# A change to a kernel

A Trainium2 kernel in raw Bass. Each change is traced through the code before it is run; then its result is given, and at the end why.

## The inputs

From the reference program:

~~~python
D_MODEL = 1024
BATCH = 1
SEQ = 2048
DEPTH = 1
DEC_BATCH = 8
DEC_SEQ = 1
PAST_LEN = 4096
PAGE_SIZE = 128
GLA_HEADS = 4
GLA_DV = D_MODEL // 2 // GLA_HEADS
GLA_DK = GLA_DV // 2
GLA_WIDTH = GLA_HEADS * GLA_DV
GLA_KWIDTH = GLA_HEADS * GLA_DK
GLA_RANK = 16
GLA_TAU = 16.0
GLA_CHUNK = 64
SWA_HEADS = 8
SWA_HD = 64
SWA_KV_HEADS = 2
SWA_GROUP = SWA_HEADS // SWA_KV_HEADS
SWA_WIDTH = SWA_HEADS * SWA_HD
SWA_KVWIDTH = SWA_KV_HEADS * SWA_HD
WINDOW = 128
MIX_WIDTH = GLA_WIDTH + SWA_WIDTH
EPS = 1e-6
NEG_INF = -1e30
SPLITS = (GLA_KWIDTH, GLA_KWIDTH, GLA_WIDTH, GLA_WIDTH, GLA_RANK,
          SWA_WIDTH, SWA_KVWIDTH, SWA_KVWIDTH, SWA_WIDTH)
IN_WIDTH = sum(SPLITS)
SPLIT_POINTS = [int(o) for o in np.cumsum(SPLITS)[:-1]]
kernel_name = "hymba_gla_swa_sink_step"
_drawn_inputs = setup_inputs
def setup_inputs(seed: int = 0) -> dict:
    key = jax.random.key(seed)
    ks = jax.random.split(key, 16)
    w_buf = min(WINDOW, PAST_LEN)
    f32 = jnp.float32
    return {
        "x_prompt": jax.random.normal(ks[0], (BATCH, SEQ, D_MODEL), f32),
        "x_sample": jax.random.normal(ks[1], (DEC_BATCH, DEC_SEQ, D_MODEL), f32),
        "state_gla": 0.5 * jax.random.normal(ks[2], (DEPTH, DEC_BATCH, GLA_HEADS, GLA_DK, GLA_DV), f32),
        "cache_win_k": jax.random.normal(ks[3], (DEPTH, DEC_BATCH, w_buf, SWA_KV_HEADS, SWA_HD), f32),
        "cache_win_v": jax.random.normal(ks[4], (DEPTH, DEC_BATCH, w_buf, SWA_KV_HEADS, SWA_HD), f32),
        "norm_in": 1.0 + 0.01 * jax.random.normal(ks[5], (DEPTH, D_MODEL), f32),
        "w_in": jax.random.normal(ks[6], (DEPTH, D_MODEL, IN_WIDTH), f32) * D_MODEL ** -0.5,
        "w_gate_up": jax.random.normal(ks[7], (DEPTH, GLA_RANK, GLA_KWIDTH), f32) * GLA_RANK ** -0.5,
        "b_gate": 0.1 * jax.random.normal(ks[8], (DEPTH, GLA_KWIDTH), f32),
        "gla_norm": 1.0 + 0.01 * jax.random.normal(ks[9], (DEPTH, GLA_DV), f32),
        "attn_sinks": 0.5 * jax.random.normal(ks[10], (DEPTH, SWA_HEADS), f32),
        "w_out": jax.random.normal(ks[11], (DEPTH, MIX_WIDTH, D_MODEL), f32) * MIX_WIDTH ** -0.5,
        "norm_f": 1.0 + 0.01 * jax.random.normal(ks[12], (D_MODEL,), f32),
    }
def setup_inputs(seed=0):
    import zlib
    import numpy as np
    out = dict(_drawn_inputs(seed))
    spreads = {}
    factors = {'norm_in': 3.645, 'gla_norm': 40.334, 'attn_sinks': 64.0, 'norm_f': 33.31}
    for name, (base, spread) in spreads.items():
        noise = np.random.default_rng([zlib.crc32(name.encode()), seed]).standard_normal(out[name].shape)
        drawn = base * np.exp(spread * noise) if base else spread * noise
        out[name] = __import__('jax').numpy.asarray(drawn.astype(out[name].dtype))
    for name, factor in factors.items():
        out[name] = (out[name] * factor).astype(out[name].dtype)
    return out
~~~

## The kernel

This version passes the check below. Parts that the changes do not touch are left out, as marked.

~~~python
from contextlib import ExitStack
import concourse.bass as bass
from concourse import mybir
F32 = mybir.dt.float32
F16 = mybir.dt.float16
BF16 = mybir.dt.bfloat16
I32 = mybir.dt.int32
ALU = mybir.AluOpType
ACT = mybir.ActivationFunctionType
AX = mybir.AxisListType
P = 128
D = 1024
DT = D // P
SEQ = 2048
NT = SEQ // P
NS = 8
EPS = 1e-6
TAU = 16.0
HG, DK, DV = 4, 64, 128
FT = HG * DK // P
KVH, GRP, HD = 2, 4, 64
RANK = 16
STACK = 64 + RANK
GROUPS = [("gqk", 512), ("sq", 512), ("sklow", 272), ("gv", 512), ("gg", 512), ("sg", 512)]
COL = {}
_c = 0
for _name, _n in GROUPS:
    COL[_name] = _c
    _c += _n
IN_W = _c
OUT_GROUPS = 2
NG = len(GROUPS) + OUT_GROUPS
# ... lines 33 to 44 left out
PREP = [2, 0, 1, 3, 4, 5, 6, 7]
# ... lines 46 to 67 left out
class Events:
    def __init__(self, sem, names):
        self.sem, self.names = sem, names
    def at(self, name, t):
        return t.n * len(self.names) + (self.names.index(name) + 1)
    def wait(self, eng, name, t):
        if not (t.static and t.off < 0):
            eng.wait_ge(self.sem, self.at(name, t))
class Ring:
    def __init__(self, banks, full, freed, filled):
        self.banks, self.full, self.freed = banks, full, freed
# ... lines 79 to 85 left out
    def bank(self, name, t):
        return self.banks[self.place[name, t.n] % 2]
    def wait_full(self, eng, name, t):
        eng.wait_ge(self.full, self.place[name, t.n] + 1)
    def wait_freed(self, eng, name, t):
        who, rank = self.release[name, t.n]
        eng.wait_ge(self.freed[who], rank)
# ... lines 93 to 99 left out
def bcast(ap, axis, n):
    ap = ap.unsqueeze(axis)
    shape = list(ap.shape)
    shape[axis] = n
    return ap.broadcast_to(shape)
def hymba_step_kernel(nc, xT_d, xq_d, xsT_d, xs_d, w_d, gin_d, gout_d, wgu_d, bg_d, sink_d, normf_d, normfT_d,
                      state_d, kcT_d, vc_d, sinks_s_d, ident_d, tri_d, lvl_d, leafscan_d, band_d, older_d, window_d,
                      y_d, ys_d, Sp_d, kp_d, vp_d, Ss_d, ksT_d, vs_d):
    with ExitStack() as ctx:
        def sb(name, shape, dt=F32):
            return ctx.enter_context(nc.sbuf_tensor(name, shape, dt))
        def sem(name):
            return ctx.enter_context(nc.semaphore(name))
        w_region = sb("w_in_hi_lo", [P, DT * IN_W])
        w_half = w_region[:, :].bitcast(F16).rearrange("p (s d c) -> p s d c", s=2, d=DT)
        w_hi, w_lo = w_half[:, 0], w_half[:, 1]
# ... lines 116 to 123 stand in the diff
        gk = sb("gla_k", [P, 2, FT, P])
        gv = sb("gla_v", [P, 2, HG * DV])
        q16 = sb("win_q_hi_lo", [P, 2, 2, GRP, P], F16)
        k16 = sb("win_k_hi_lo", [P, 2, 2, 2 * P], F16)
# ... lines 128 to 146 left out
        gates = part(D)
        PT = part(2 * 2 * 2 * P).bitcast(F16).rearrange("p (s m l h c) -> p s m l h c", s=2, m=2, l=2, h=2)
        assert at[0] == 4096
        EX = part(8 * FT * P).rearrange("p (s f c) -> p s f c", s=8, f=FT)
# ... lines 151 to 188 left out
        inv = sb("inv_scale", [P, NG])
# ... lines 190 to 196 left out
        isc = sb("row_unscale", [P, 2])
# ... lines 198 to 223 left out
        pj_filled = [(u, n, reader[u]) for u, n in (
            ("bc", 0), ("sklow", 0), ("bc", 1), ("gqk", 0), ("sq", 0), ("sklow", 1), ("gv", 0), ("gqk", 1), ("sq", 1),
            ("gv", 1), ("gg", 0), ("sg", 0), ("gg", 1), ("sg", 1), ("bc", 2), ("gqk", 2), ("bc", 3))]
        for n in range(1, NT - 1):
# ... lines 228 to 237 stand in the diff
                           "s0", "s1", "s2", "s3", "leaf0", "leaf1", "L1", "L2", "y0", "y1")
                        if on_pe(n) or u not in ("leaf0", "leaf1")])
        tr_filled = []
        for n in range(NT):
# ... lines 242 to 261 left out
        act_u = Events(sem("act_norm"), ["ssq", "ln", "exp", "hi"])
        dve_u = Events(sem("dve_norm"), ["ms", "n0", "n1", "rstd", "diag", "lo"])
        act_g = Events(sem("act_gla"), ["az", "ez", "l1", "leaf", "E"])
        dve_g = Events(sem("dve_gla"), ["mz", "la", "lc", "scan", "D", "leaf", "Q", "QF", "L16"])
        pool_g = Events(sem("pool_gla"), ["leaf", "D"])
        pool_w = Events(sem("pool_win"), ["gs"])
        win_kept = Events(sem("window_kept"), ["win"])
        dve_w = Events(sem("dve_win"), ["m0", "m1", "m2", "m3", "esi", "den", "rden"])
        act_w = Events(sem("act_win"), ["p0", "p1", "p2", "p3", "es"])
        act_q = Events(sem("act_query_hi"), ["qh"])
        dve_k = Events(sem("dve_key_hi"), ["kh", "gh"])
        act_p = Events(sem("act_probs_hi"), ["h0", "h1", "h2", "h3"])
        dve_p = Events(sem("dve_probs"), ["k0", "k1", "k2", "k3"])
        dve_v = Events(sem("dve_values"), ["vd", "vh", "vl"])
# ... lines 276 to 279 left out
        pe_pv = Events(sem("pe_pv"), ["pv0", "pv1", "pv2", "pv3"])
        pe_o = Events(sem("pe_gla_out"), ["o"])
        dve_o = Events(sem("dve_out"), ["sg", "amw", "oms", "on0", "on1", "orstd", "gg", "am", "amc", "rsc", "rscs", "gsc0",
                                        "gsc1", "isc"])
        dve_f = Events(sem("dve_final"), ["hms", "hn0", "hn1", "hr", "y"])
        act_o = Events(sem("act_out"), ["oss", "oln", "oexp", "hi0", "hi1", "hss", "hln", "hexp"])
        kT_in = sem("sample_keys_in")
# ... lines 287 to 300 stand in the diff
            return w_region[:, w_at[0] - n:w_at[0]]
        s_states_at = [xq[:, :].rearrange("p (b f c) -> p b f c", b=NS // 2, f=FT),
                       xT[:, :, :].rearrange("p d c -> p (d c)").rearrange("p (b f c) -> p b f c", b=NS // 2, f=FT)]
        s_early = u_hi[:, 1].rearrange("p d c -> p (d c)").bitcast(F32)
# ... lines 305 to 309 left out
        s_km = [m.rearrange("p (b c) -> p b c", b=2)[0:NS] for m in (
            u_lo[:, 1].rearrange("p d c -> p (d c)").bitcast(F32),
            q16[:, 0].rearrange("p l f c -> p (l f c)").bitcast(F32),
            wpart(2 * HG * DK), wpart(2 * HG * DK))]
        s_qs = wpart(NS * (NS * 8 + 8))
        s_p = wpart(P)[0:NS * 8]
        s_st = wpart(8)[0:NS * 8]
# ... lines 317 to 324 stand in the diff
        s_on = wpart(7 * NS * HG).rearrange("p (s c) -> p s c", s=7)
        s_am = wpart(6 * NS).rearrange("p (s b) -> p s b", s=6)
        s_hn = wpart(6 * NS).rearrange("p (s b) -> p s b", s=6)
        s_sink = sb("sample_sinks", [NS * 8, 2])
# ... lines 329 to 331 left out
        def after(eng, step):
            who, name = step.split("_")
            smp[who].wait(eng, name, Tile(0))
# ... lines 335 to 372 left out
        def _(sp):
            def load_xT(t):
                n = t.tokens
                if not (t.static and t.off < 1):
                    dve_u.wait(sp, "lo", t + -1)
# ... lines 378 to 494 left out
        def _(pe):
            def split_product(out, terms, start=True, stop=True):
                last = len(terms) - 1
                for i, (a_hi, a_lo, b_hi, b_lo) in enumerate(terms):
                    nc.tensor.matmul(out, a_hi, b_hi, start=start and i == 0, stop=False)
                    nc.tensor.matmul(out, a_hi, b_lo, start=False, stop=False)
                    mm = nc.tensor.matmul(out, a_lo, b_hi, start=False, stop=stop and i == last)
                return mm
# ... lines 503 to 508 left out
            def features(t, bank, at_, c0, ntile, step=P):
                n = t.tokens
                for f in range(ntile):
                    c = c0 + f * P
                    mm = split_product(bank[:, at_ + f * step:at_ + f * step + n],
                                       [(w_hi[:, d, c:c + P], w_lo[:, d, c:c + P],
                                         u_hi[:, t.p, d, 0:n], u_lo[:, t.p, d, 0:n]) for d in range(DT)])
                return mm
# ... lines 517 to 553 left out
            def proj(t, name, d1=DT, between={}):
# ... lines 555 to 670 left out
            def gla_out(t):
# ... lines 672 to 696 left out
            def turn_out(t, g):
# ... lines 698 to 705 left out
                tp.then_inc(tr.full, 1)
            def out_proj(t, g, d0=0, d1=DT):
# ... lines 708 to 722 left out
                if d1 == DT:
                    mm.then_inc(at_ring.full, 1)
            S = Tile(NT)
            def s_begin(name):
                pj.wait_free(pe, name, S)
                return pj.bank(name, S)
            def s_turn_low():
                bank = s_begin("low")
                pj.wait_freed(pe, "sklow", S)
                nc.tensor.transpose(bank[0:RANK, 0:NS], glow[:, :], ident[0:NS, 0:NS]).then_inc(pj.full, 1)
            def s_gate_up():
                bank = s_begin("z")
                pj.wait_freed(pe, "low", S)
                for f in range(FT):
                    mm = nc.tensor.matmul(bank[:, f * NS:f * NS + NS], wgu[0:RANK, f * P:f * P + P], glT[:, :],
                                          start=True, stop=True)
                mm.then_inc(pj.full, 1)
            def s_turn_keys():
# ... lines 741 to 744 left out
                tp.then_inc(pj.full, 1)
            def s_scores():
                bank = s_begin("sc")
                pj.wait_freed(pe, "sq", S)
                after(pe, "dve_kT")
                for b in range(NS):
                    mm = nc.tensor.matmul(bank[0:NS * 8, 0:P], s_qs[:, NS * 8 * b:NS * 8 * (b + 1)], s_kT[:, b, :],
                                          start=b == 0, stop=b == NS - 1)
                mm.then_inc(pj.full, 1)
            def s_outer(r):
                bank = s_begin(f"kv{r}")
                after(pe, f"pool_km{r}")
                pe.wait_ge(s_gv_taken, 1)
                for b in range(2):
                    for h in range(HG):
                        c, o = (2 * b + h // 2) * DV, DK * (h % 2)
                        mm = nc.tensor.matmul(bank[o:o + DK, c:c + DV], s_km[r][:, b, h * DK:h * DK + DK],
                                              gv[0:NS, S.p, h * DV:h * DV + DV], start=True, stop=True)
                mm.then_inc(pj.full, 1)
            def s_turn_probs():
                bank = s_begin("pT")
                after(pe, "dve_pn")
                nc.tensor.transpose(bank[:, 0:NS * 8], s_p, ident[0:NS * 8, 0:NS * 8]).then_inc(pj.full, 1)
            def s_values():
                bank = s_begin("pv")
                pj.wait_freed(pe, "pT", S)
                pe.wait_ge(v_in, 48)
# ... lines 772 to 782 stand in the diff
                mm = rows(S, accG, 0, COL["gv"], 512, d0, d1)
                if d1 == DT:
                    mm.then_inc(s_gv_full, 1)
            def s_gla_out(b0, b1):
                bank = pj.bank("o", S)
                if b0 == 0:
                    s_begin("o")
                    pj.wait_freed(pe, "kv3", S)
# ... lines 791 to 796 left out
                if b1 == NS:
                    mm.then_inc(pj.full, 1)
            def s_sum(name, step, src):
                bank = s_begin(name)
# ... lines 801 to 815 stand in the diff
                nc.tensor.matmul(accS[:, 0:2 * P], idle[:, 0:P], idle, start=True, stop=True)
            pe.wait_ge(ones_set, 1)
            gain_sum()
# ... lines 819 to 842 left out
            def body(t):
                nxt = t + 1
# ... lines 845 to 883 left out
                if early:
# ... lines 885 to 890 left out
                    out_proj(t, 0, 5)
                    out_proj(t, 1)
                    proj(t + 2, "gqk")
                    bc(t + 3)
# ... lines 895 to 956 stand in the diff
            def square_rows(t):
                n, s = t.tokens, xst[0:t.tokens, t.p]
                act.wait_ge(xq_in, (t.n + 1) * 16)
                nc.scalar.activation(xq[0:n, :], xq[0:n, :], ACT.Square, accum_out=s[:, 0:1]).then_inc(act_u.sem, 1)
            def norm_rows(t):
# ... lines 962 to 965 left out
                nc.scalar.activation(s[:, 3:4], s[:, 2:3], ACT.Exp, scale=-0.5).then_inc(act_u.sem, 1)
            def split_u(t):
# ... lines 968 to 971 left out
                nc.scalar.copy(u_hi[:, t.p, :, 0:n], xT[:, :, 0:n]).then_inc(act_u.sem, 1)
            def take_qk(t):
# ... lines 974 to 977 left out
                nc.scalar.activation(gk[:, t.p, :, 0:n], bank[:, 2:4, 0:n], ACT.Identity,
                                     scale=inv[:, 0:1]).then_inc(pj.freed["act"], 1)
            def take_sq(t):
                n = t.tokens
                pj.wait_full(act, "sq", t)
                bank = pj.bank("sq", t)[:, :].rearrange("p (f c) -> p f c", f=4)
                if t.sample:
# ... lines 985 to 990 left out
                    q.then_inc(pj.freed["act"], 1)
                else:
                    nc.scalar.activation(q16[:, t.p, 0], bank, ACT.Identity, scale=V_UNIT).then_inc(act_q.sem, 1)
            def take_gate(t, g):
# ... lines 995 to 1003 left out
                nc.scalar.activation(gates[0:n, g * 512:g * 512 + 512], pj.bank(name, t)[0:n, :], ACT.Silu,
                                     scale=inv[0:n, 4 + g:5 + g]).then_inc(pj.freed["act"], 1)
            def take_gv(t):
                pj.wait_full(act, "gv", t)
                nc.scalar.activation(gv[:, t.p, :], pj.bank("gv", t)[:, :], ACT.Identity, scale=inv[:, 3:4]
                                     ).then_inc(pj.freed["act"], 1)
            def take_low(t):
                tr.wait_full(act, "glT", t)
                nc.scalar.copy(glT16[:, :], tr.bank("glT", t).bitcast(F16)[0:STACK, 0:P]).then_inc(tr.freed["act"], 1)
            def first_take_low():
                act.wait_ge(low_turned, 1)
                nc.scalar.copy(glT16[:, :], accS[:, :].bitcast(F16)[0:STACK, 0:P]).then_inc(low_taken, 1)
            def log_gate(t):
# ... lines 1017 to 1022 left out
                nc.scalar.activation(EX[:, 1], EX[:, 1], ACT.Exp, scale=-1.0).then_inc(act_g.sem, 1)
# ... lines 1024 to 1042 left out
            def probs_hi(t, u):
# ... lines 1044 to 1048 left out
                nc.scalar.activation(PT[:, u % 2, 0, 0], tr.bank(f"pt{u}", t)[:, 0:2 * P].rearrange(
                    "p (h c) -> p h c", h=2), ACT.Identity, scale=P_TOP).then_inc(act_p.sem, 1)
# ... lines 1051 to 1059 left out
            def take_kst(t):
                tr.wait_full(act, "KST", t)
                nc.scalar.copy(KST[:, :], tr.bank("KST", t)[:, 0:2 * P]).then_inc(tr.freed["act"], 1)
            def head_norm(t):
# ... lines 1064 to 1072 left out
                nc.scalar.activation(ost[0:n, 3, :], ost[0:n, 2, :], ACT.Exp, scale=-0.5).then_inc(act_o.sem, 1)
            def take_out(t, g):
                n = t.tokens
                tr.wait_full(act, f"og{g}", t)
                bank = tr.bank(f"og{g}", t)[:, :].rearrange("p (f c) -> p f c", f=4)
                nc.scalar.copy(ogT_hi[:, 4 * g:4 * g + 4, 0:n], bank[:, :, 0:n]).then_inc(act_o.sem, 1)
            def split_out(t):
                dve_o.wait(act, "rscs", t)
# ... lines 1081 to 1089 left out
            def final_root(t):
# ... lines 1091 to 1094 left out
                nc.scalar.activation(hst[0:n, 3:4], hst[0:n, 2:3], ACT.Exp, scale=-0.5).then_inc(act_o.sem, 1)
            def hi_w(i):
# ... lines 1097 to 1099 left out
                src, hi = staged(i), w_slice(PREP[i], w_hi, wo_hi)
# ... lines 1101 to 1104 left out
            def s_step(out, x, fn, **kw):
                nc.scalar.activation(out, x, fn, **kw).then_inc(smp["act"].sem, 1)
            def s_take_gv():
                act.wait_ge(s_gv_full, 1)
                nc.scalar.activation(gv[0:NS, S.p, :], accG[0:NS, :], ACT.Identity, scale=inv[0:NS, 3:4]
                                     ).then_inc(s_gv_taken, 1)
            def s_take_kt():
                pj.wait_full(act, "kt", S)
                nc.scalar.copy(s_kt, pj.bank("kt", S)[0:NS, 0:HG * DK]).then_inc(pj.freed["act"], 1)
            def s_take_kv():
                pj.wait_full(act, "sklow", S)
                bank = pj.bank("sklow", S)
                nc.scalar.activation(glow[:, :], bank[0:NS, 2 * P:2 * P + RANK], ACT.Identity, scale=inv[0:NS, 2:3])
                nc.scalar.activation(s_knew[:, :], bank[:, 0:NS], ACT.Identity, scale=inv[:, 2:3])
                nc.scalar.activation(s_vnew, bank[0:NS, P:2 * P], ACT.Identity, scale=inv[0:NS, 2:3]
                                     ).then_inc(pj.freed["act"], 1)
            def s_low():
# ... lines 1122 to 1132 stand in the diff
                s_step(s_z[:, 1], s_z[:, 0], ACT.Abs)
                after(act, "act_az")
                s_step(s_z[:, 1], s_z[:, 1], ACT.Exp, scale=-1.0)
                after(act, "act_ez")
                s_step(s_z[:, 1], s_z[:, 1], ACT.Ln, bias=1.0)
# ... lines 1138 to 1140 left out
            def s_probs():
                after(act, "dve_nm")
                s_step(s_st[:, 3:4], s_sink[:, 0:1], ACT.Exp, bias=s_st[:, 1:2])
                nc.scalar.activation(s_p, pj.bank("sc", S)[0:NS * 8, 0:P], ACT.Exp, bias=s_st[:, 1:2],
                                     accum_out=s_st[:, 4:5]).then_inc(pj.freed["act"], 1)
# ... lines 1146 to 1173 left out
            def body(t):
                nxt = t + 1
# ... lines 1176 to 1228 left out
                    final_square(t)
                    take_qk(t + 2)
                else:
                    take_qk(t + 2)
# ... lines 1233 to 1264 stand in the diff
            s_rsqrt(s_hn[:, 1, :], s_hn[:, 2, :], s_hn[:, 3, :], "hs", ["hln"])
        @block.vector
        def _(dve):
            V = nc.vector
# ... lines 1269 to 1277 left out
            def mean_square(t):
                s = xst[0:t.tokens, t.p]
                act_u.wait(dve, "ssq", t)
                V.tensor_scalar(s[:, 1:2], s[:, 0:1], 1.0 / D, EPS, ALU.mult, ALU.add).then_inc(dve_u.sem, 1)
# ... lines 1282 to 1288 left out
            def scale_u(t):
# ... lines 1290 to 1295 left out
                u.then_inc(pj.freed["dve"], 1)
            def split_u(t):
                n = t.tokens
                act_u.wait(dve, "hi", t)
                V.tensor_tensor(u_lo[:, t.p, :, 0:n], xT[:, :, 0:n], u_hi[:, t.p, :, 0:n],
                                ALU.subtract).then_inc(dve_u.sem, 1)
            def take_kv(t):
                pj.wait_full(dve, "sklow", t)
# ... lines 1304 to 1310 left out
                low = bank[:, 2 * P:2 * P + RANK]
                V.tensor_scalar(g[:, 0:RANK], low, V_UNIT, None, ALU.mult).then_inc(dve_k.sem, 1)
# ... lines 1313 to 1317 left out
                V.scalar_tensor_tensor(out=g[:, 32:32 + RANK], in0=low, scalar=V_UNIT, in1=g[:, 0:RANK],
                                       op0=ALU.mult, op1=ALU.subtract).then_inc(pj.freed["dve"], 1)
            def split_v(t):
                v = v16[:, t.p]
                pj.wait_freed(dve, "sklow", t)
# ... lines 1323 to 1329 left out
            def take_sq(t):
                act_q.wait(dve, "qh", t)
                V.scalar_tensor_tensor(out=q16[:, t.p, 1], in0=pj.bank("sq", t)[:, :].rearrange(
                    "p (f c) -> p f c", f=GRP), scalar=V_UNIT, in1=q16[:, t.p, 0], op0=ALU.mult, op1=ALU.subtract
                                       ).then_inc(pj.freed["dve"], 1)
# ... lines 1335 to 1351 left out
            def sums(t):
# ... lines 1353 to 1358 left out
                for f in range(FT):
                    V.tensor_tensor_scan(bsum[:, f, :], leafscan[:, 0, :], EX[:, 2, f, :], 0.0, ALU.mult, ALU.add)
                    sc = V.tensor_tensor_scan(lsum[:, f, :], leafscan[:, 1, :], EX[:, 3, f, :], 0.0, ALU.mult, ALU.add)
# ... lines 1362 to 1367 left out
            def factors(t):
# ... lines 1369 to 1479 left out
            def gate_gla(t):
# ... lines 1481 to 1485 left out
                for h in range(HG):
                    g = gates[0:n, h * DV:h * DV + DV]
                    gg = V.scalar_tensor_tensor(out=g, in0=accG[0:n, h * DV:h * DV + DV], scalar=o[:, 5, h:h + 1],
# ... lines 1489 to 1520 left out
            def residual(t, groups=range(OUT_GROUPS)):
                n = t.tokens
                dve.wait_ge(xres_in, (t.n + 1) * 16)
                dve_o.wait(dve, "isc", t)
                for g in groups:
                    at_ring.wait_full(dve, f"y{g}", t)
                    x = xres[0:n, g * 512:g * 512 + 512]
                    V.scalar_tensor_tensor(out=x, in0=at_ring.bank(f"y{g}", t)[0:n, :], scalar=isc[0:n, g:g + 1],
                                           in1=x, op0=ALU.mult, op1=ALU.add).then_inc(at_ring.freed["dve"], 1)
            def final_mean(t):
                h = hst[0:t.tokens]
                act_o.wait(dve, "hss", t)
                V.tensor_scalar(h[:, 1:2], h[:, 0:1], 1.0 / D, EPS, ALU.mult, ALU.add).then_inc(dve_f.sem, 1)
# ... lines 1534 to 1540 left out
            def gain_squares():
                V.tensor_tensor(gsq[:, :], gin[:, :], gin[:, :], ALU.mult).then_inc(gain_dve, 1)
                dve.wait_ge(gain_dve, 1)
                V.tensor_reduce(gcol[:, 0:1], gsq[:, :], AX.X, ALU.add).then_inc(gain, 1)
            def power_steps(total, col, done, n0):
                half_exp, unscale, scale = (col[:, k:k + 1].bitcast(I32) for k in (1, 2, 3))
                V.tensor_scalar(half_exp, total.bitcast(I32), 24, None, ALU.logical_shift_right).then_inc(done, 1)
                dve.wait_ge(done, n0 + 1)
                V.tensor_scalar(scale, half_exp, -EXP_ONE, 189 * EXP_ONE, ALU.mult, ALU.add)
                V.tensor_scalar(unscale, half_exp, EXP_ONE, 65 * EXP_ONE, ALU.mult, ALU.add).then_inc(done, 1)
                dve.wait_ge(done, n0 + 2)
# ... lines 1552 to 1579 left out
            def lo_w(i, half):
                dve.wait_ge(w_hi_done, 2 * i + half + 1)
                d = slice(4 * half, 4 * half + 4)
                lo = V.scalar_tensor_tensor(out=w_slice(PREP[i], w_lo, wo_lo)[:, d], in0=staged(i)[:, d],
                                            scalar=half_scale(i, half), in1=w_slice(PREP[i], w_hi, wo_hi)[:, d],
                                            op0=ALU.mult, op1=ALU.subtract)
                if half:
                    lo.then_inc(w_lo_done, 1)
            S = Tile(NT)
            def s_done(ins):
                ins.then_inc(smp["dve"].sem, 1)
            def s_freed(ins):
                ins.then_inc(pj.freed["dve"], 1)
            def s_take_z():
                pj.wait_full(dve, "z", S)
                for f in range(FT):
                    z = V.tensor_scalar(s_z[:, 0, f, :], pj.bank("z", S)[:, f * NS:f * NS + NS], bg[:, f:f + 1], None,
                                        ALU.add)
# ... lines 1598 to 1605 stand in the diff
                pj.wait_freed(dve, "sklow", S)
                s_done(V.tensor_copy(s_kT[:, :, P - 1:P], s_knew[:, :].unsqueeze(2)))
            def s_row_max():
                pj.wait_full(dve, "sc", S)
                after(dve, "dve_ns")
                s_done(V.tensor_reduce(s_st[:, 0:1], pj.bank("sc", S)[0:NS * 8, 0:P], AX.X, ALU.max, negate=True))
                after(dve, "dve_mx")
                s_done(V.tensor_scalar(s_st[:, 1:2], s_st[:, 0:1], s_sink[:, 1:2], None, ALU.min))
            def s_normalise():
                pj.wait_freed(dve, "sc", S)
                s_done(V.tensor_tensor(s_st[:, 5:6], s_st[:, 4:5], s_st[:, 3:4], ALU.add))
                after(dve, "dve_den")
                s_done(V.reciprocal(s_st[:, 6:7], s_st[:, 5:6]))
                after(dve, "dve_rden")
                s_done(V.tensor_scalar(s_p, s_p, s_st[:, 6:7], None, ALU.mult))
            def s_states(r):
                after(dve, "pool_sa")
                pj.wait_full(dve, f"kv{r}", S)
                s = s_states_at[r // 2][:, 2 * (r % 2):2 * (r % 2) + 2].rearrange("p b f c -> p (b f c)")
                s_freed(V.tensor_tensor(s, s, pj.bank(f"kv{r}", S)[:, :], ALU.add))
            def s_take_probs():
# ... lines 1627 to 1633 stand in the diff
                    g = V.tensor_tensor(s_og[r:r + HD, 4:8, :], pj.bank("pv", S)[r:r + HD, 0:8 * NS].rearrange(
                        "p (b h) -> p h b", b=NS)[:, GRP * h:GRP * h + GRP, :], s_gates[r:r + HD, 4:8, :], ALU.mult)
                s_freed(g)
            def s_squares():
                pj.wait_full(dve, "o", S)
                o = pj.bank("o", S)[:, 0:NS * HG]
                s_freed(V.tensor_copy(s_on[:, 6, :], o))
                pj.wait_freed(dve, "o", S)
                s_done(V.tensor_tensor(s_on[:, 0, :], s_on[:, 6, :], s_on[:, 6, :], ALU.mult))
            def s_mean_squares():
                pj.wait_full(dve, "ss", S)
                s_freed(V.tensor_scalar(s_on[:, 1, :], pj.bank("ss", S)[:, 0:NS * HG], 1.0 / DV, EPS, ALU.mult,
                                        ALU.add))
# ... lines 1647 to 1654 left out
            def s_split_out():
                after(dve, "dve_gg")
                pj.wait_freed(dve, "pv", S)
# ... lines 1658 to 1670 left out
                s_done(V.tensor_tensor(s_ogl, s_og, s_ogh, ALU.subtract))
                s_done(V.tensor_scalar(s_am[:, 5, :], s_am[:, 2, :], 1.0 / O_TOP, None, ALU.mult))
            def s_residual():
# ... lines 1674 to 1682 stand in the diff
                    s_done(V.scalar_tensor_tensor(out=s_y[:, k], in0=s_y[:, k],
                                                  scalar=inv[:, len(GROUPS) + g:len(GROUPS) + g + 1], in1=s_x[:, k],
                                                  op0=ALU.mult, op1=ALU.add))
# ... lines 1686 to 1689 left out
                pj.wait_full(dve, "hs", S)
                s_freed(V.tensor_scalar(s_hn[:, 1, :], pj.bank("hs", S)[:, 0:NS], 1.0 / D, EPS, ALU.mult, ALU.add))
# ... lines 1692 to 1767 left out
            def body(t):
                nxt = t + 1
# ... lines 1770 to 1821 left out
                if early:
                    scale_u(t + 2)
                    split_u(t + 2)
                    factors(nxt)
                    residual(t)
                    mean_square(t + 3)
                    norm_x(t + 3)
# ... lines 1829 to 1836 stand in the diff
                    if t.n + 3 <= NT:
                        norm_x(t + 3)
                        scale_u(t + 3)
                    residual(t, [1])
            iterations(dve, body)
            t = Tile(NT - 1)
            dve.wait_ge(s_sink_in, 16 * NS)
            s_done(V.tensor_scalar(s_sink[:, 1:2], s_sink[:, 0:1], -1.0, None, ALU.mult))
# ... lines 1845 to 1888 stand in the diff
            s_final_norm()
        @block.gpsimd
        def _(pool):
            G = nc.gpsimd
# ... lines 1893 to 1901 left out
            def gates_over_sums(t):
                dve_w.wait(pool, "rden", t)
                pj.wait_freed(pool, "sg", t)
                g = gates[:, 512:1024].rearrange("p (h c) -> p h c", h=8)
                G.tensor_tensor(g, g, bcast(wst[:, 5, :], 2, HD), ALU.mult).then_inc(pool_w.sem, 1)
            def split_gate_weight():
# ... lines 1908 to 1910 left out
                for r in (0, 32, 64):
                    hi = G.tensor_scalar(wgu16[r:r + RANK, :], wgu[r:r + RANK, :], zcol[r:r + RANK, 4:5], None, ALU.mult)
                hi.then_inc(z_split, 1)
                w = wgu[64:STACK, :]
                G.tensor_scalar(w, w, zcol[64:STACK, 4:5], None, ALU.mult).then_inc(z_split, 1)
                pool.wait_ge(z_split, 2)
                G.tensor_tensor(wgu16[64:STACK, :], w, wgu16[64:STACK, :], ALU.subtract).then_inc(z_split, 1)
            split_gate_weight()
            pool.wait_ge(w_lo_done, NG)
            G.memset(QE, 0.0).then_inc(init, 1)
# ... lines 1921 to 1925 left out
            def s_step(ins):
                ins.then_inc(smp["pool"].sem, 1)
# ... lines 1928 to 1930 left out
            S = Tile(NT)
            pj.wait_freed(pool, "gqk", S)
            s_step(G.memset(s_q2, 0.0))
            for h, ready in enumerate(("q2z", "q2a")):
# ... lines 1935 to 1943 stand in the diff
            pool_w.wait(pool, "gs", Tile(NT - 1))
            after(pool, "act_a")
            pool.wait_ge(state_in, 32)
# ... lines 1947 to 1957 stand in the diff
                                   ).then_inc(smp["pool"].sem, 1)
def _columns():
    import numpy as np
    heads = np.concatenate([np.arange(HD) + HD * (GRP * kv + f) for f in range(GRP) for kv in range(KVH)])
    gq, gk, gv, gg, low, sq, sk, sv, sg = np.split(
# ... lines 1963 to 2037 left out
~~~

## The check

Each version is built for the chip and then run in the instruction-level simulator with its race detector on. The run must end, and the outputs must be finite and agree with the reference within bounds. A version can fail by a data race, a semaphore race, a deadlock, NaN or inf, wrong values, a read of memory that it has not written, or a refusal by the build. The simulator fills memory that was never written with NaN and refuses most reads of bytes that still belong to an earlier tile.

## Change 1, to the kernel above

~~~diff
--- before.py
+++ after.py
@@ -116,8 +116,8 @@
         wo_hi = sb("w_out_hi", [P, DT, D], F16)
         wo_lo = sb("w_out_lo", [P, DT, D], F16)
         xT = sb("xT", [P, DT, P])
-        u_hi = sb("u_hi", [P, 2, DT, P], F16)
-        u_lo = sb("u_lo", [P, 2, DT, P], F16)
+        u_both = sb("u_hi_lo", [P, 2, 2, DT, P], F16)
+        u_hi, u_lo = u_both[:, 0], u_both[:, 1]
         xq = sb("x_rows", [P, D])
         og_rows = xq[:, :].bitcast(F16).rearrange("p (l c) -> p l c", l=2)
         gq = sb("gla_q", [P, 2, FT, P])
@@ -228,10 +228,9 @@
             pj_filled += [(u, n + ahead, reader[u]) for u, ahead in (
                 ("sq", 1), ("sklow", 1), ("gv", 1), ("gg", 1), ("sg", 1), ("gqk", 2), ("bc", 3)) if n + ahead <= NT]
         pj_filled += [(u, NT, who) for u, who in (
-            ("kt", "act"), ("sklow", "act"), ("low", "act"), ("z", "dve"),
-            ("gates", "act"), ("sq", "act"), ("kv0", "dve"), ("kv1", "dve"), ("sc", "act"),
-            ("kv2", "dve"), ("pT", "dve"), ("kv3", "dve"), ("o", "dve"), ("pv", "dve"), ("ss", "dve"),
-            ("y", "dve"), ("hs", "dve"))]
+            ("sklow", "act"), ("gates", "dve"), ("sq", "act"), ("kt", "act"), ("low", "act"), ("z", "dve"),
+            ("sc", "act"), ("pT", "dve"), ("kv0", "dve"), ("kv1", "dve"), ("pv", "dve"), ("kv2", "dve"),
+            ("kv3", "dve"), ("o", "dve"), ("ss", "dve"), ("y", "dve"), ("hs", "dve"))]
         pj = Ring(banks[0:2], sem("proj_full"), {"act": sem("proj_freed_act"), "dve": sem("proj_freed_dve")}, pj_filled)
         at_ring = Ring(banks[2:4], sem("attn_full"), {"dve": sem("attn_freed_dve")},
                        [(u, n, "dve") for n in range(NT) for u in (
@@ -287,14 +286,15 @@
         v_in = sem("sample_values_in")
         state_in = sem("sample_state_in")
         s_sink_in = sem("sample_sinks_in")
+        s_gates_done = sem("sample_gates_done")
         s_gv_full = sem("sample_values_summed")
         s_gv_taken = sem("sample_values_taken")
         sx_in = sem("sample_x_in")
         smp = {"act": Events(sem("sample_act"), ["az", "ez", "l1", "a", "es", "oln", "oexp", "hln", "hexp"]),
                "dve": Events(sem("sample_dve"), [
-                   "ns", "mz", "la", "kT", "mx", "nm", "den", "rden", "pn", "sq", "n0", "n1", "rstd", "on", "gg", "am", "amc", "rsc", "rscs", "og", "hi", "lo",
-                   "isc", "h0", "h1", "hsq", "hsum", "hn0", "hn1", "hr", "hn", "out"]),
-               "pool": Events(sem("sample_pool"), ["q2z", "q2a", "q2", "km0", "km1", "sa0", "sa", "qsz", "km2", "km3", "am"])}
+                   "ns", "kT", "mz", "la", "mx", "nm", "den", "rden", "pn", "sq", "n0", "n1", "rstd", "on", "gg", "am", "amc", "rsc", "rscs", "og", "hi", "lo",
+                   "isc", "ysc", "h0", "h1", "hsq", "hsum", "hn0", "hn1", "hr", "hn", "out"]),
+               "pool": Events(sem("sample_pool"), ["q2z", "q2a", "q2", "qsz", "km0", "km1", "sa0", "sa", "km2", "km3", "am"])}
         w_at = [0]
         def wpart(n):
             w_at[0] += n
@@ -317,8 +317,9 @@
         s_pT = wpart(NS * 8).rearrange("p (b h) -> p b h", b=NS)
         s_gates = wpart(DT * NS).rearrange("p (d b) -> p d b", d=DT)
         s_og = wpart(DT * NS).rearrange("p (d b) -> p d b", d=DT)
-        s_ogh = wpart(DT * NS // 2).bitcast(F16).rearrange("p (d b) -> p d b", d=DT)
-        s_ogl = wpart(DT * NS // 2).bitcast(F16).rearrange("p (d b) -> p d b", d=DT)
+        s_og16 = wpart(DT * NS).bitcast(F16).rearrange("p (d l b) -> p d l b", d=DT, l=2)
+        s_ogh, s_ogl = s_og16[:, :, 0], s_og16[:, :, 1]
+        s_graw = wpart(DT * NS).rearrange("p (d b) -> p d b", d=DT)
         s_x = wpart(DT * NS).rearrange("p (d b) -> p d b", d=DT)
         s_y = wpart(DT * NS).rearrange("p (d b) -> p d b", d=DT)
         s_h2 = wpart(DT * NS).rearrange("p (d b) -> p d b", d=DT)
@@ -772,11 +773,43 @@
                 for b in range(NS):
                     mm = nc.tensor.matmul(bank[:, 8 * b:8 * b + 8], s_v[:, b, :], s_pT[:, b, :], start=True, stop=True)
                 mm.then_inc(pj.full, 1)
+            def stacked(out, terms):
+                last = len(terms) - 1
+                both = out.rearrange("p (l b) -> p l b", l=2)
+                for i, (a_hi, a_lo, b) in enumerate(terms):
+                    if i < last:
+                        nc.tensor.matmul(both, a_hi, b, start=i == 0, stop=False)
+                    nc.tensor.matmul(out[:, 0:NS], a_lo, b[:, 0], start=False, stop=False)
+                    if i == last:
+                        mm = nc.tensor.matmul(both, a_hi, b, start=False, stop=True)
+                return mm
             def s_gates(f0, f1):
                 bank = s_begin("gates") if f0 == 0 else pj.bank("gates", S)
-                mm = features(S, bank, f0 * NS, COL["gg"] + f0 * P, f1 - f0, step=NS)
+                for f in range(f0, f1):
+                    c = COL["gg"] + f * P
+                    mm = stacked(bank[:, f * 2 * NS:(f + 1) * 2 * NS],
+                                 [(w_hi[:, d, c:c + P], w_lo[:, d, c:c + P], u_both[:, :, S.p, d, 0:NS])
+                                  for d in range(DT)])
                 if f1 == DT:
                     mm.then_inc(pj.full, 1)
+            def s_sq(f):
+                bank = s_begin("sq") if f == 0 else pj.bank("sq", S)
+                mm = features(S, bank, f * P, COL["sq"] + f * P, 1)
+                if f == GRP - 1:
+                    mm.then_inc(pj.full, 1)
+            def sample_projections(t):
+                proj(S, "sklow")
+                s_gv(0, 4)
+                for d in range(DT):
+                    out_proj(t, 0, d, d + 1)
+                    if d % 2 == 0:
+                        s_gates(d, d + 2)
+                    else:
+                        s_gv(4 + d // 2, 5 + d // 2)
+                for d in range(DT):
+                    out_proj(t, 1, d, d + 1)
+                    if d % 2 == 0:
+                        s_sq(d // 2)
             def s_gv(d0, d1):
                 if d0 == 0:
                     dve_o.wait(pe, "gg", S + -2)
@@ -801,15 +834,17 @@
                 after(pe, step)
                 nc.tensor.matmul(bank[:, 0:src.shape[1]], ones[:, :].broadcast_to([P, P]), src, start=True, stop=True
                                  ).then_inc(pj.full, 1)
-            def s_out_proj():
-                bank = s_begin("y")
-                after(pe, "dve_lo")
-                for k in range(DT):
+            def s_out_proj(k0, k1):
+                bank = pj.bank("y", S)
+                if k0 == 0:
+                    s_begin("y")
+                    after(pe, "dve_lo")
+                for k in range(k0, k1):
                     c = k * P
-                    mm = split_product(bank[:, k * NS:k * NS + NS],
-                                       [(wo_hi[:, f, c:c + P], wo_lo[:, f, c:c + P], s_ogh[:, f, :], s_ogl[:, f, :])
-                                        for f in range(DT)])
-                mm.then_inc(pj.full, 1)
+                    mm = stacked(bank[:, k * 2 * NS:(k + 1) * 2 * NS],
+                                 [(wo_hi[:, f, c:c + P], wo_lo[:, f, c:c + P], s_og16[:, f]) for f in range(DT)])
+                if k1 == DT:
+                    mm.then_inc(pj.full, 1)
             pe.wait_ge(zeros_set, 1)
             idle = vf[:, 1, :].bitcast(BF16)
             for _ in range(WARM_UP):
@@ -895,62 +930,53 @@
                 else:
                     proj(nxt, "sg")
                     proj(t + 2, "gqk")
-                    out_proj(t, 0)
-                    out_proj(t, 1, 0, 6)
                     if t.n + 3 <= NT:
+                        out_proj(t, 0)
+                        out_proj(t, 1, 0, 5)
                         bc(t + 3)
-                    out_proj(t, 1, 6)
+                        out_proj(t, 1, 5)
+                    else:
+                        sample_projections(t)
             iterations(pe, body)
             t = Tile(NT - 1)
             scores(t, 0)
             s_turn_keys()
-            proj(S, "sklow")
-            s_gv(0, 2)
+            s_turn_low()
+            s_gate_up()
             turn_probs(t, 0)
             turn_probs(t, 1)
             scores(t, 1)
-            s_turn_low()
-            s_gv(2, 4)
-            s_gate_up()
-            s_gates(0, 2)
-            s_gv(4, 5)
+            s_scores()
             values(t, 0)
             values(t, 1)
-            s_gates(2, 4)
-            s_gv(5, 6)
             leaf_scores(t)
-            s_gates(4, 6)
-            s_gv(6, 7)
             turn_probs(t, 2)
             turn_probs(t, 3)
-            s_gates(6, 8)
-            s_gv(7, 8)
             level_scores(t, "L1", 0)
             level_scores(t, "L2", 2)
+            s_turn_probs()
             values(t, 2)
             values(t, 3)
             turn_keys(t)
-            proj(S, "sq")
-            gla_out(t)
             s_outer(0)
             s_outer(1)
-            s_scores()
+            gla_out(t)
+            s_values()
+            s_outer(2)
             turn_out(t, 0)
             turn_out(t, 1)
-            s_outer(2)
-            out_proj(t, 0, 0, 3)
-            s_turn_probs()
-            out_proj(t, 0, 3, 4)
             s_outer(3)
             state_update(t)
             for k in range(4):
-                out_proj(t, 0, 4 + k, 5 + k)
+                out_proj(t, 0, 2 * k, 2 * k + 2)
                 s_gla_out(2 * k, 2 * k + 2)
-            s_values()
-            out_proj(t, 1, 0, 3)
+            out_proj(t, 1, 0, 2)
             s_sum("ss", "dve_sq", s_on[:, 0, :])
-            out_proj(t, 1, 3)
-            s_out_proj()
+            out_proj(t, 1, 2, 5)
+            for k in range(DT):
+                s_out_proj(k, k + 1)
+                if k < 3:
+                    out_proj(t, 1, 5 + k, 6 + k)
             s_sum("hs", "dve_hsum", s_hn[:, 0, :])
         @block.scalar
         def _(act):
@@ -1122,11 +1148,10 @@
                 pj.wait_full(act, "low", S)
                 nc.scalar.copy(glT[:, :], pj.bank("low", S)[0:RANK, 0:NS]).then_inc(pj.freed["act"], 1)
             def s_take_gates():
-                pj.wait_full(act, "gates", S)
-                bank = pj.bank("gates", S)[:, 0:DT * NS].rearrange("p (d b) -> p d b", d=DT)
-                nc.scalar.activation(s_gates[:, 0:4], bank[:, 0:4], ACT.Silu, scale=inv[:, 4:5])
-                nc.scalar.activation(s_gates[:, 4:8], bank[:, 4:8], ACT.Silu, scale=inv[:, 5:6]
-                                     ).then_inc(pj.freed["act"], 1)
+                pj.wait_freed(act, "gates", S)
+                nc.scalar.activation(s_gates[:, 0:4], s_graw[:, 0:4], ACT.Silu, scale=inv[:, 4:5])
+                nc.scalar.activation(s_gates[:, 4:8], s_graw[:, 4:8], ACT.Silu, scale=inv[:, 5:6]
+                                     ).then_inc(s_gates_done, 1)
                 nc.scalar.preload_act_table_set(LOG_EXP_SET)
             def s_log_gate():
                 pj.wait_freed(act, "z", S)
@@ -1233,32 +1258,33 @@
                     if t.n + 3 <= NT:
                         square_rows(t + 3)
                         norm_rows(t + 3)
+                    else:
+                        s_take_kv()
+                        s_take_gv()
+                        take_sq(S)
                     final_square(t)
             iterations(act, body)
             t = Tile(NT - 1)
             s_take_kt()
+            s_low()
             probs(t, 0)
             probs(t, 1)
-            s_take_kv()
             final_root(t + -1)
             probs_hi(t, 0)
             probs_hi(t, 1)
-            s_low()
+            s_log_gate()
             probs(t, 2)
             probs(t, 3)
             sink_term(t)
-            s_log_gate()
             s_decay()
             probs_hi(t, 2)
             probs_hi(t, 3)
-            s_take_gv()
+            s_probs()
             s_take_gates()
+            head_norm(t)
             take_kst(t)
-            take_sq(S)
-            head_norm(t)
             take_out(t, 0)
             take_out(t, 1)
-            s_probs()
             s_rsqrt(s_on[:, 1, :], s_on[:, 2, :], s_on[:, 3, :], "ss", ["oln"])
             final_square(t)
             final_root(t)
@@ -1598,8 +1624,14 @@
                 s_freed(z)
                 pj.wait_freed(dve, "z", S)
                 s_done(V.tensor_scalar(s_z[:, 2], s_z[:, 0], 0.0, None, ALU.min))
+            def s_sum_gates():
+                pj.wait_full(dve, "sq", S)
+                pj.wait_full(dve, "gates", S)
+                s_freed(V.tensor_reduce(s_graw, pj.bank("gates", S)[:, 0:2 * DT * NS].rearrange(
+                    "p (d l b) -> p d b l", d=DT, l=2), AX.X, ALU.add))
             def s_log_decay():
                 after(dve, "act_l1")
+                after(dve, "dve_mz")
                 s_done(V.tensor_tensor(s_z[:, 3], s_z[:, 2], s_z[:, 1], ALU.subtract))
             def s_window():
                 dve.wait_ge(kT_in, 16)
@@ -1627,7 +1659,7 @@
                 pj.wait_full(dve, "pT", S)
                 s_freed(V.tensor_copy(s_pT, pj.bank("pT", S)[:, 0:8 * NS].rearrange("p (b h) -> p b h", b=NS)))
             def s_gate_window():
-                pj.wait_freed(dve, "gates", S)
+                dve.wait_ge(s_gates_done, 1)
                 pj.wait_full(dve, "pv", S)
                 for h in range(KVH):
                     r = h * HD
@@ -1674,9 +1706,11 @@
                 pj.wait_full(dve, "y", S)
                 dve.wait_ge(sx_in, 16)
                 after(dve, "dve_isc")
-                s_freed(V.tensor_tensor(s_y, pj.bank("y", S)[:, 0:DT * NS].rearrange("p (d b) -> p d b", d=DT),
-                                        bcast(s_am[:, 5, :], 1, DT), ALU.mult))
+                s_freed(V.tensor_reduce(s_y, pj.bank("y", S)[:, 0:2 * DT * NS].rearrange(
+                    "p (d l b) -> p d b l", d=DT, l=2), AX.X, ALU.add))
                 pj.wait_freed(dve, "y", S)
+                s_done(V.tensor_tensor(s_y, s_y, bcast(s_am[:, 5, :], 1, DT), ALU.mult))
+                after(dve, "dve_ysc")
                 half = DT // OUT_GROUPS
                 for g in range(OUT_GROUPS):
                     k = slice(g * half, g * half + half)
@@ -1829,8 +1863,7 @@
                     scale_u(t + 3)
                 else:
                     split_v(nxt)
-                    if t.n != NT - 2:
-                        factors(nxt)
+                    factors(nxt)
                     if t.n + 3 <= NT:
                         mean_square(t + 3)
                     residual(t, [0])
@@ -1845,44 +1878,43 @@
             row_max(t, 0)
             row_max(t, 1)
             final_mean(t + -1)
-            factors(t)
+            s_sum_gates()
+            s_window()
             take_pt(t, 0)
             take_pt(t, 1)
             row_max(t, 2)
             row_max(t, 3)
+            s_take_z()
             sink_steps(t)
-            s_take_z()
             assemble_leaves(t)
+            s_log_decay()
             denominators(t)
-            s_log_decay()
+            s_row_max()
             take_pt(t, 2)
             take_pt(t, 3)
+            s_normalise()
+            s_take_probs()
             assemble_levels(t)
             final_scale(t + -1)
             gate_window(t)
+            s_states(0)
             mean_heads(t)
-            s_window()
-            s_states(0)
+            s_states(1)
             gate_gla(t)
             scale_rows(t)
-            s_states(1)
-            s_row_max()
+            s_gate_window()
             take_out(t, 0)
             take_out(t, 1)
-            s_normalise()
             s_states(2)
-            s_take_probs()
             s_states(3)
             update_state(t)
             V.tensor_scalar(vdiff[:, :], vf[:, t.p, :], inv[:, 2:3], 1.0 / V_UNIT, ALU.mult, ALU.mult
                             ).then_inc(v_last, 1)
             s_squares()
-            s_gate_window()
-            residual(t, [0])
             s_mean_squares()
             s_gate_gla()
             s_split_out()
-            residual(t, [1])
+            residual(t)
             final_mean(t)
             final_scale(t)
             s_residual()
@@ -1935,9 +1967,12 @@
                 r = h * DK
                 after(pool, f"pool_{ready}")
                 s_step(G.tensor_copy(s_q2[r:r + DK, :, :, h], gq[r:r + DK, S.p, :, 0:NS]))
+            after(pool, "pool_q2")
+            pj.wait_full(pool, "sq", S)
+            s_step(G.memset(s_qs, 0.0))
             pj.wait_freed(pool, "kt", S)
             for r in range(2):
-                after(pool, ("pool_q2", "pool_km0")[r])
+                after(pool, ("pool_qsz", "pool_km0")[r])
                 mask_keys(r)
             after(pool, "pool_km1")
             gates_over_sums(Tile(NT - 1))
@@ -1947,11 +1982,8 @@
             for i, s in enumerate(s_states_at):
                 a = s_z[:, 4, :, NS // 2 * i:NS // 2 * (i + 1)].rearrange("p f b -> p b f")
                 s_step(G.tensor_tensor(s, s, bcast(a, 3, DV), ALU.mult))
-            after(pool, "pool_sa")
-            pj.wait_full(pool, "sq", S)
-            s_step(G.memset(s_qs, 0.0))
             for r in range(2, 4):
-                after(pool, ("pool_qsz", "pool_km2")[r - 2])
+                after(pool, ("pool_sa", "pool_km2")[r - 2])
                 mask_keys(r)
             after(pool, "dve_am")
             G.partition_all_reduce(s_am[:, 1, :], s_am[:, 0, :], P, bass.bass_isa.ReduceOp.max
~~~

### Trace

1. The diff, in order.
- `u_both` [P,2,2,DT,P] F16 replaces two tensors; `u_hi`/`u_lo` become views.
- The sample part of `pj_filled` is reordered; the reader of "gates" becomes dve.
- `s_gates_done` is new. The dve list moves "kT" to second place and adds "ysc"; the pool list moves "qsz" before "km0".
- `s_og16` interleaves hi/lo; `s_graw` is a new `wpart` of 64 words.
- PE: `stacked`, `s_sq`, `sample_projections` and a sliced `s_out_proj`; sample projections move into the body of t=14, and the epilogue is reordered.
- ACT: `s_take_gates` reads `s_graw`; `s_take_kv`, `s_take_gv`, `take_sq(S)` move into the body.
- DVE: `s_sum_gates`, a two-step `s_residual`, `factors(nxt)` always in the body, reordered epilogue.
- Pool: the `s_qs` memset moves before the key masks.

2. Ring order on PE. Body t=14 fills gqk16 by `proj(t + 2, "gqk")`, then sklow, gates (d=0), sq. The epilogue fills kt, low, z, sc, pT, kv0, kv1, pv, kv2, kv3, o, ss, y, hs. That is the new list entry for entry.

3. Free ranks. DVE frees: `s_sum_gates`, `s_take_z`, `s_take_probs`, `s_states(0)`, `(1)`, `s_gate_window`, `s_states(2)`, `(3)`, `s_squares`, `s_mean_squares`, and `s_residual` twice. The list's dve entries read gates, z, pT, kv0, kv1, pv, kv2, kv3, o, ss, y, hs: equal. ACT: sklow, sq, kt, low, sc: equal.

4. Event lists. DVE order is ns, kT (`s_window`), mz, la, mx, nm, den, rden, pn, sq and so on; "ysc" falls between isc and h0, where its `s_done` sits. Pool order is q2z, q2a, q2, qsz, km0, km1, sa0, sa, km2, km3, am. Both agree, so the counts mean what their names say.

5. Slices. `s_gates(d, d+2)` for d=0,2,4,6 covers 0..8. `s_gv` takes (0,4), then 4,5,6,7 at d=1,3,5,7; full is raised at d1=8. `s_sq` runs 0..3 and increments at `f == GRP - 1`. `out_proj(t,1)` gets (0,2), (2,5), then 5,6,7. Nothing is missed or doubled.

6. `stacked`. Output is 16 columns per feature tile: 8·16=128, within a 512-word bank. For i=0 the wide matmul has start=True over all 16; `a_lo` then adds into columns 0..7; the last pair puts `a_lo` first and closes with the wide one. Columns 0..7 hold hi·hi+lo·hi, 8..15 hold hi·lo. The next group's start clears bits for the whole bank but not data, as the Trainium skill's PSUM page states, and finished groups add nothing more. The moving operand `u_both[:, :, S.p, d, 0:NS]` is [P,2,8] with outer step 2048 elements, legal along the partition; `s_og16[:, f]` is 16 contiguous elements. The rearrangement `p (d l b) -> p d b l` sums l correctly, with one PSUM input.

7. Are `wpart` bytes written while `w_in` is still read? `wpart` lies at the start of `w_region`, over `w_hi`. The last reader is now `s_sq`. `s_sum_gates` has `pj.wait_full(dve, "sq", S)` before writing `s_graw`; the pool memset of `s_qs` has the same wait. Matmuls complete in order, so the sq increment covers gates and gv too. `s_gates` follows `s_graw`; `s_st`, `s_p` and `s_pT` follow the scores. `s_vnew`'s place is not printed; formerly, too, `s_take_kv` did not wait for the later projections.

8. Does `accG` overlap? `s_gv` keeps `dve_o.wait(pe, "gg", S + -2)`, tile 14. Before `gla_out(15)` now stands `s_outer(0)` with `pe.wait_ge(s_gv_taken, 1)`, so ACT's read is over. `gv[:, 0]` of tile 14 is overwritten after `s_gv_full`, raised by a matmul at the end of PE's body 14, behind tile 14's readers.

9. Deadlock at the seam. sklow needs sg15's bank; gates needs gqk16 freed, `take_qk(t + 2)`, printed earlier on ACT. sq needs sklow freed by `s_take_kv`. `take_sq(S)` may wait for qsz (lines left out): pool needs gqk freed and sq full, neither depending on ACT beyond that point. `final_square(14)` follows; DVE's `final_mean(14)` needs it, then `s_sum_gates` frees gates, then kt fills. `residual(14)` sits ahead in DVE. No cycle.

10. Epilogue cycle test. low needs sq, z needs kt, sc needs low: ACT frees all early. `s_turn_probs` needs pn: `s_row_max`, `s_probs`, `s_normalise`; PE has issued `turn_probs(2)`, `(3)` before it. kv0 needs sc, kv1 needs pT. pv needs `s_states(0)`, which needs pool sa, hence rden(15) and act a; both precede. kv2 needs `s_states(1)`, behind `mean_heads`, behind `head_norm`, behind `gla_out`, which PE issues first. kv3 needs pv freed by `s_gate_window`, which needs `s_gates_done`, set before `head_norm`. y1 of tile 15 takes L2's bank, freed by `assemble_levels`. KST is copied before `take_out`. It closes.

11. DMA waits met earlier. `s_window` waits `kT_in` before `final_scale(14)`, where it formerly came after; `s_values` waits `v_in` earlier. If the key load queues behind the store of y(14) on one queue, DVE and that queue would wait on each other. The issuing lines are left out, so this stays open.

12. `factors(15)` moved into body 14. For t<14 the same call already ran at this place, and the epilogue issues no new log-gate work for tile 15 on ACT, so its inputs are produced in the body. Its internal waits are not printed; the dve_g order is kept.

13. Same-engine reads. `s_residual` waits for the freed increment, then `after(dve, "dve_ysc")`, which closes the new read of `s_y`. `s_log_decay` gains `after(dve, "dve_mz")`. `s_take_gates` waits gates freed, so `s_graw` is written.

14. Two views. `u_hi[:, 1]` and `u_lo[:, 1]` stay contiguous per partition, so `s_early` and `s_km[0]` flatten. `s_km[1]` over `q16[:, 0]` is written after kt freed, past `scores(14)`.

15. Weighing. No printed line yields a fault. The riskiest new access is the DVE write of `s_graw` over weights, closed by `pj.wait_full(dve, "sq", S)`. What remains is a possible hang over the earlier `kT_in` and `v_in` waits. A pass is expected; failing that, a deadlock.

Verdict before the run: it passes the check (chance of passing: 75 in 100).

### Result

The version passed the check. It also gave the right result on a Trainium2 chip.

## Why change 1 passed

A near version failed with a data race:

~~~text
RaceCondition: Single-core race (core 0)
READ(u_hi_lo) without proper synchronization with prior op WRITE(u_hi_lo) which is DVE instruction #2122, but this READ is only synchronized with DVE instructions through #2121.
Prior Instruction I-14453 : DVE TensorScalarPtr wait:S[proj_freed_dve]>=51 out=[dt.float32@u_hi_lo_set+800:[[2048, 128], [1, 16]]] in=[dt.float32@u_hi_lo_set+768:[[2048, 128], [1, 16]], 0] op0=AluOpType.min reverse0=False op1=AluOpType.bypass reverse1=False apply_transpose=False is_tensor_scalar_addr=False is_scalar_tensor_tensor=False is_tensor_tensor_scan=False negate_second_output=False  update:S[sample_dve]++1
[cut]
~~~

From that version to this one (the hunks that bear on the fault; 7 others are left out):

~~~diff
--- before.py
+++ after.py
@@ -1624,10 +1628,9 @@
                 pj.wait_full(dve, "sq", S)
                 pj.wait_full(dve, "gates", S)
-                s_done(V.tensor_reduce(s_graw, pj.bank("gates", S)[:, 0:2 * DT * NS].rearrange(
+                s_freed(V.tensor_reduce(s_graw, pj.bank("gates", S)[:, 0:2 * DT * NS].rearrange(
                     "p (d l b) -> p d b l", d=DT, l=2), AX.X, ALU.add))
-                after(dve, "dve_graw")
-                s_freed(V.tensor_copy(s_h2, s_graw))
             def s_log_decay():
                 after(dve, "act_l1")
+                after(dve, "dve_mz")
                 s_done(V.tensor_tensor(s_z[:, 3], s_z[:, 2], s_z[:, 1], ALU.subtract))
             def s_window():
~~~

The place most easily broken is `s_log_decay`, which reads `s_z[:, 2]`. The change moves it ahead of `denominators(t)`. Its old wait `after(dve, "act_l1")` reaches back only to the freed increment of "z", because `s_log_gate` begins with `pj.wait_freed(act, "z", S)`. The write of `s_z[:, 2]`, the `ALU.min` step counted as "mz", comes after that increment.

The near version's message names that write: I-14453, op0 min, waiting on `proj_freed_dve`, updating `sample_dve`, from offset 768 to 800, two slices of 16 words apart, as `s_z[:, 0]` and `s_z[:, 2]` are. It says that the read is ordered only through #2121, likely the freeing add just before #2122. The read is likely the subtract in `s_log_decay`, the only printed reader of `s_z[:, 2]`. The near version lacks `after(dve, "dve_mz")`; this version has it.

As the message puts it, this read lacks proper synchronization, and the Trainium skill's VectorE page agrees that a same-engine read after write is not safe by itself: on this engine it needs a wait or an explicit drain. In the kernel before the change, `denominators(t)` stood between, and its own waits on later DVE increments likely ordered the pair; those lines are left out. On the chip the near version was not run.

The trace in hindsight. The forecast was right. Step 13 holds the deciding line, "`s_log_decay` gains `after(dve, "dve_mz")`", but only in passing: it does not say that "act_l1" covers no more than the freeing add, or that the call moved ahead of `denominators(t)`. Step 15 names `s_graw` as the riskiest access instead. In the simulator the pass settles the `kT_in` and `v_in` doubt of step 11. Steps 9, 11 and 12 rest partly on left-out lines, and step 7 leaves the place of `s_vnew` to them.

To carry over. When a Vector step is moved earlier past other Vector steps, check that each of its inputs is covered by a wait on the increment of its writer or of a later Vector instruction, or by an explicit drain; a wait through another engine may reach only an earlier instruction of the same helper.
